# Spatial gating phase: projection tiles issued ahead, gate values copied in halves during the layer norm, scratch layout shifted to match

A Trainium2 kernel in raw Bass, reviewed for correctness before it was run.

## The reference

~~~python
import math
import jax, jax.numpy as jnp
from jax import lax
import numpy as np
D_MODEL = 1024
BATCH = 1
SEQ = 1024
DEPTH = 2
CHUNK = 64
SSD_HEADS = 16
SSD_HEAD_DIM = 64
SSD_INNER = SSD_HEADS * SSD_HEAD_DIM
SSD_GROUPS = 2
SSD_STATE = 128
SSD_CONV = 4
SSD_CHUNK = CHUNK
SSD_CONV_DIM = SSD_INNER + 2 * SSD_GROUPS * SSD_STATE
SGU_BLOCK = 128
SGU_GROUPS = 8
SGU_WIDTH = 1024
SGU_GROUP_DIM = SGU_WIDTH // SGU_GROUPS
EVEN_IN = SSD_INNER + SSD_CONV_DIM + SSD_HEADS + 2 * SGU_WIDTH
EVEN_MIX = SSD_INNER + SGU_WIDTH
DIFF_HEADS = 8
DIFF_HEAD_DIM = 64
DIFF_V_DIM = 2 * DIFF_HEAD_DIM
DIFF_QK = DIFF_HEADS * 2 * DIFF_HEAD_DIM
Q_BLOCK = 128
D_FF = 4 * D_MODEL
DEEPNORM_ALPHA = (2 * DEPTH) ** 0.25
DEEPNORM_BETA = (8 * DEPTH) ** -0.25
N_EVEN = (DEPTH + 1) // 2
N_ODD = DEPTH // 2
LN_EPS = 1e-5
kernel_name = 'hybrid_ssd_sgu_diffattn_deepnorm'
def layer_norm(x, g, b):
    xf = x.astype(jnp.float32)
    mu = jnp.mean(xf, axis=-1, keepdims=True)
    var = jnp.mean(jnp.square(xf - mu), axis=-1, keepdims=True)
    y = (xf - mu) * lax.rsqrt(var + LN_EPS) * g.astype(jnp.float32) + b.astype(jnp.float32)
    return y.astype(x.dtype)
def rms_norm(x, w):
    xf = x.astype(jnp.float32)
    y = xf * lax.rsqrt(jnp.mean(jnp.square(xf), axis=-1, keepdims=True) + LN_EPS)
    return (y * w.astype(jnp.float32)).astype(x.dtype)
def causal_dwconv(x, w, b):
    c = x.shape[-1]
    y = lax.conv_general_dilated(x, w[:, None, :].astype(x.dtype), window_strides=(1,),
                                 padding=[(SSD_CONV - 1, 0)],
                                 dimension_numbers=('NWC', 'WIO', 'NWC'),
                                 feature_group_count=c)
    return y + b.astype(x.dtype)
def ssd_chunked_scan(x, dt, a, bm, cm):
    bsz, s, h, p = x.shape
    L = SSD_CHUNK
    nc = s // L
    g = SSD_GROUPS
    hg = h // g
    n = bm.shape[-1]
    xdt = (x * dt[..., None]).reshape(bsz, nc, L, g, hg, p)
    da = (dt * a).reshape(bsz, nc, L, g, hg)
    bm = bm.reshape(bsz, nc, L, g, n)
    cm = cm.reshape(bsz, nc, L, g, n)
    a_cs = jnp.cumsum(da, axis=2)
    causal = jnp.tril(jnp.ones((L, L), dtype=bool))
    seg = a_cs[:, :, :, None] - a_cs[:, :, None, :]
    decay = jnp.exp(jnp.where(causal[None, None, :, :, None, None], seg, -jnp.inf))
    cb = jnp.einsum('bctgn,bcsgn->bctsg', cm, bm)
    y_diag = jnp.einsum('bctsgh,bcsghp->bctghp', cb[..., None] * decay, xdt)
    state_decay = jnp.exp(a_cs[:, :, -1:] - a_cs)
    chunk_states = jnp.einsum('bclgn,bclgh,bclghp->bcghpn', bm, state_decay, xdt)
    chunk_decay = jnp.exp(a_cs[:, :, -1])
    def step(state, inp):
        s_c, d_c = inp
        return d_c[..., None, None] * state + s_c, state
    h0 = jnp.zeros((bsz, g, hg, p, n), jnp.float32)
    _, prev = lax.scan(step, h0, (jnp.moveaxis(chunk_states, 1, 0), jnp.moveaxis(chunk_decay, 1, 0)))
    prev = jnp.moveaxis(prev, 0, 1)
    y_off = jnp.einsum('bctgn,bcghpn,bctgh->bctghp', cm, prev, jnp.exp(a_cs))
    return (y_diag + y_off).reshape(bsz, s, h, p)
def ssd_mixer(z, xbc, dt_raw, conv_w, conv_b, dt_bias, a_log, d_skip, norm_w):
    bsz, s, _ = z.shape
    f32 = jnp.float32
    xbc = jax.nn.silu(causal_dwconv(xbc, conv_w, conv_b))
    xs, bm, cm = jnp.split(xbc, [SSD_INNER, SSD_INNER + SSD_GROUPS * SSD_STATE], axis=-1)
    xs = xs.astype(f32).reshape(bsz, s, SSD_HEADS, SSD_HEAD_DIM)
    bm = bm.astype(f32).reshape(bsz, s, SSD_GROUPS, SSD_STATE)
    cm = cm.astype(f32).reshape(bsz, s, SSD_GROUPS, SSD_STATE)
    dt = jax.nn.softplus(dt_raw.astype(f32) + dt_bias.astype(f32))
    a = -jnp.exp(a_log.astype(f32))
    y = ssd_chunked_scan(xs, dt, a, bm, cm) + xs * d_skip.astype(f32)[:, None]
    y = y.reshape(bsz, s, SSD_INNER) * jax.nn.silu(z.astype(f32))
    yg = y.reshape(bsz, s, SSD_GROUPS, SSD_INNER // SSD_GROUPS)
    yg = yg * lax.rsqrt(jnp.mean(jnp.square(yg), axis=-1, keepdims=True) + LN_EPS)
    y = yg.reshape(bsz, s, SSD_INNER) * norm_w.astype(f32)
    return y.astype(z.dtype)
def sgu_mixer(proj, ln_g, ln_b, w_s, b_s):
    bsz, s, _ = proj.shape
    u, v = jnp.split(jax.nn.gelu(proj, approximate=False), 2, axis=-1)
    v = layer_norm(v, ln_g, ln_b)
    nb = s // SGU_BLOCK
    v = v.reshape(bsz, nb, SGU_BLOCK, SGU_GROUPS, SGU_GROUP_DIM)
    cpos = jnp.arange(SGU_BLOCK) // CHUNK
    mask = cpos[:, None] >= cpos[None, :]
    w = jnp.where(mask[None], w_s, jnp.zeros_like(w_s))
    mixed = jnp.einsum('gts,bnsgc->bntgc', w, v) + b_s.T[None, None, :, :, None]
    return u * mixed.reshape(bsz, s, SGU_WIDTH)
def alibi_slopes(n_heads):
    return jnp.exp2(-8.0 * jnp.arange(1, n_heads + 1, dtype=jnp.float32) / n_heads)
def diff_attention(x, w_qkv, lq1, lk1, lq2, lk2, subln_w, w_out, lambda_init):
    bsz, s, _ = x.shape
    f32 = jnp.float32
    qkv = x @ w_qkv
    q, k, v = jnp.split(qkv, [DIFF_QK, 2 * DIFF_QK], axis=-1)
    q = q.reshape(bsz, s, DIFF_HEADS, 2, DIFF_HEAD_DIM)
    k = k.reshape(bsz, s, DIFF_HEADS, 2, DIFF_HEAD_DIM)
    v = v.reshape(bsz, s, DIFF_HEADS, DIFF_V_DIM)
    lam = (jnp.exp(jnp.sum(lq1.astype(f32) * lk1.astype(f32)))
           - jnp.exp(jnp.sum(lq2.astype(f32) * lk2.astype(f32))) + lambda_init)
    slopes = alibi_slopes(DIFF_HEADS)
    nb = s // Q_BLOCK
    qb = jnp.moveaxis(q.reshape(bsz, nb, Q_BLOCK, DIFF_HEADS, 2, DIFF_HEAD_DIM), 1, 0)
    k_pos = jnp.arange(s)
    scale = DIFF_HEAD_DIM ** -0.5
    def block(args):
        q_i, i = args
        q_pos = i * Q_BLOCK + jnp.arange(Q_BLOCK)
        sc = jnp.einsum('bqhmd,bkhmd->bhmqk', q_i, k, preferred_element_type=f32) * scale
        dist = jnp.abs(q_pos[:, None] - k_pos[None, :]).astype(f32)
        allowed = (k_pos[None, :] // CHUNK) <= (q_pos[:, None] // CHUNK)
        bias = jnp.where(allowed[None], -slopes[:, None, None] * dist[None], -jnp.inf)
        pr = jax.nn.softmax(sc + bias[None, :, None], axis=-1)
        attn = pr[:, :, 0] - lam * pr[:, :, 1]
        return jnp.einsum('bhqk,bkhe->bqhe', attn.astype(v.dtype), v)
    o = lax.map(block, (qb, jnp.arange(nb)))
    o = jnp.moveaxis(o, 0, 1).reshape(bsz, s, DIFF_HEADS, DIFF_V_DIM)
    o = rms_norm(o, subln_w) * (1.0 - lambda_init)
    return o.reshape(bsz, s, DIFF_HEADS * DIFF_V_DIM) @ w_out
def setup_inputs(seed: int = 0) -> dict:
    key = jax.random.key(seed)
    ks = jax.random.split(key, 28)
    f32 = jnp.float32
    def nrm(k, shape, sd):
        return sd * jax.random.normal(k, shape, f32)
    x = jax.random.normal(ks[0], (BATCH, SEQ, D_MODEL), f32)
    even_w_in = nrm(ks[1], (N_EVEN, D_MODEL, EVEN_IN), D_MODEL ** -0.5)
    even_conv_w = nrm(ks[2], (N_EVEN, SSD_CONV, SSD_CONV_DIM), SSD_CONV ** -0.5)
    even_conv_b = nrm(ks[3], (N_EVEN, SSD_CONV_DIM), 0.01)
    dt0 = jnp.exp(jax.random.uniform(ks[4], (N_EVEN, SSD_HEADS), f32, math.log(1e-3), math.log(1e-1)))
    even_dt_bias = dt0 + jnp.log(-jnp.expm1(-dt0))
    even_a_log = jnp.log(jax.random.uniform(ks[5], (N_EVEN, SSD_HEADS), f32, 1.0, 16.0))
    even_d = 1.0 + nrm(ks[6], (N_EVEN, SSD_HEADS), 0.1)
    even_ssd_norm_w = 1.0 + nrm(ks[7], (N_EVEN, SSD_INNER), 0.02)
    even_sgu_ln_g = 1.0 + nrm(ks[8], (N_EVEN, SGU_WIDTH), 0.02)
    even_sgu_ln_b = nrm(ks[9], (N_EVEN, SGU_WIDTH), 0.02)
    even_sgu_w = nrm(ks[10], (N_EVEN, SGU_GROUPS, SGU_BLOCK, SGU_BLOCK), 0.5 * SGU_BLOCK ** -0.5)
    even_sgu_b = 1.0 + nrm(ks[11], (N_EVEN, SGU_GROUPS, SGU_BLOCK), 0.02)
    even_w_out = nrm(ks[12], (N_EVEN, EVEN_MIX, D_MODEL), EVEN_MIX ** -0.5 * DEEPNORM_BETA)
    w_qk = nrm(ks[13], (N_ODD, D_MODEL, 2 * DIFF_QK), D_MODEL ** -0.5)
    w_v = nrm(ks[14], (N_ODD, D_MODEL, DIFF_HEADS * DIFF_V_DIM), D_MODEL ** -0.5 * DEEPNORM_BETA)
    odd_w_qkv = jnp.concatenate([w_qk, w_v], axis=-1)
    odd_lambda_q1 = nrm(ks[15], (N_ODD, DIFF_HEAD_DIM), 0.1)
    odd_lambda_k1 = nrm(ks[16], (N_ODD, DIFF_HEAD_DIM), 0.1)
    odd_lambda_q2 = nrm(ks[17], (N_ODD, DIFF_HEAD_DIM), 0.1)
    odd_lambda_k2 = nrm(ks[18], (N_ODD, DIFF_HEAD_DIM), 0.1)
    odd_subln_w = 1.0 + nrm(ks[19], (N_ODD, DIFF_V_DIM), 0.02)
    odd_w_out = nrm(ks[20], (N_ODD, DIFF_HEADS * DIFF_V_DIM, D_MODEL),
                    (DIFF_HEADS * DIFF_V_DIM) ** -0.5 * DEEPNORM_BETA)
    ln_mix_g = 1.0 + nrm(ks[21], (DEPTH, D_MODEL), 0.02)
    ln_mix_b = nrm(ks[22], (DEPTH, D_MODEL), 0.02)
    ln_ffn_g = 1.0 + nrm(ks[23], (DEPTH, D_MODEL), 0.02)
    ln_ffn_b = nrm(ks[24], (DEPTH, D_MODEL), 0.02)
    mlp_w_up = nrm(ks[25], (DEPTH, D_MODEL, D_FF), D_MODEL ** -0.5 * DEEPNORM_BETA)
    mlp_w_down = nrm(ks[26], (DEPTH, D_FF, D_MODEL), D_FF ** -0.5 * DEEPNORM_BETA)
    return {'x': x, 'even_w_in': even_w_in, 'even_conv_w': even_conv_w, 'even_conv_b': even_conv_b,
            'even_dt_bias': even_dt_bias, 'even_a_log': even_a_log, 'even_d': even_d,
            'even_ssd_norm_w': even_ssd_norm_w, 'even_sgu_ln_g': even_sgu_ln_g,
            'even_sgu_ln_b': even_sgu_ln_b, 'even_sgu_w': even_sgu_w, 'even_sgu_b': even_sgu_b,
            'even_w_out': even_w_out, 'odd_w_qkv': odd_w_qkv, 'odd_lambda_q1': odd_lambda_q1,
            'odd_lambda_k1': odd_lambda_k1, 'odd_lambda_q2': odd_lambda_q2, 'odd_lambda_k2': odd_lambda_k2,
            'odd_subln_w': odd_subln_w, 'odd_w_out': odd_w_out, 'ln_mix_g': ln_mix_g, 'ln_mix_b': ln_mix_b,
            'ln_ffn_g': ln_ffn_g, 'ln_ffn_b': ln_ffn_b, 'mlp_w_up': mlp_w_up, 'mlp_w_down': mlp_w_down}
def reference(x, even_w_in, even_conv_w, even_conv_b, even_dt_bias, even_a_log, even_d,
              even_ssd_norm_w, even_sgu_ln_g, even_sgu_ln_b, even_sgu_w, even_sgu_b, even_w_out,
              odd_w_qkv, odd_lambda_q1, odd_lambda_k1, odd_lambda_q2, odd_lambda_k2, odd_subln_w,
              odd_w_out, ln_mix_g, ln_mix_b, ln_ffn_g, ln_ffn_b, mlp_w_up, mlp_w_down):
    h = x
    split_pts = [SSD_INNER, SSD_INNER + SSD_CONV_DIM, SSD_INNER + SSD_CONV_DIM + SSD_HEADS]
    for l in range(DEPTH):
        i = l // 2
        if l % 2 == 0:
            proj = h @ even_w_in[i]
            z, xbc, dt_raw, sgu_in = jnp.split(proj, split_pts, axis=-1)
            y_a = ssd_mixer(z, xbc, dt_raw, even_conv_w[i], even_conv_b[i], even_dt_bias[i],
                            even_a_log[i], even_d[i], even_ssd_norm_w[i])
            y_b = sgu_mixer(sgu_in, even_sgu_ln_g[i], even_sgu_ln_b[i], even_sgu_w[i], even_sgu_b[i])
            mix = jnp.concatenate([y_a, y_b], axis=-1) @ even_w_out[i]
        else:
            lambda_init = 0.8 - 0.6 * math.exp(-0.3 * l)
            mix = diff_attention(h, odd_w_qkv[i], odd_lambda_q1[i], odd_lambda_k1[i],
                                 odd_lambda_q2[i], odd_lambda_k2[i], odd_subln_w[i], odd_w_out[i],
                                 lambda_init)
        h = layer_norm(DEEPNORM_ALPHA * h + mix, ln_mix_g[l], ln_mix_b[l])
        f = jnp.square(jax.nn.relu(h @ mlp_w_up[l])) @ mlp_w_down[l]
        h = layer_norm(DEEPNORM_ALPHA * h + f, ln_ffn_g[l], ln_ffn_b[l])
    return h
_drawn_inputs = setup_inputs
def setup_inputs(seed=0):
    import zlib
    import numpy as np
    out = dict(_drawn_inputs(seed))
    spreads = {}
    factors = {'even_conv_b': 8.0,
     'even_d': 3.546,
     'even_ssd_norm_w': 50.484,
     'even_sgu_ln_g': 189.415,
     'even_sgu_ln_b': 184.017,
     'even_sgu_b': 30.243,
     'odd_lambda_q1': 3.991,
     'odd_lambda_k1': 5.457,
     'odd_lambda_q2': 4.257,
     'odd_lambda_k2': 8.0,
     'odd_subln_w': 73.863}
    for name, (base, spread) in spreads.items():
        noise = np.random.default_rng([zlib.crc32(name.encode()), seed]).standard_normal(out[name].shape)
        drawn = base * np.exp(spread * noise) if base else spread * noise
        out[name] = __import__('jax').numpy.asarray(drawn.astype(out[name].dtype))
    for name, factor in factors.items():
        out[name] = (out[name] * factor).astype(out[name].dtype)
    return out
~~~

## The kernel before

This version passed the check below.

Parts that the change does not touch are left out, as marked.

~~~python
import math
from contextlib import ExitStack, contextmanager
import concourse.bass as bass
from concourse import mybir
F32 = mybir.dt.float32
F32R = mybir.dt.float32r
ALU = mybir.AluOpType
ACT = mybir.ActivationFunctionType
P = 128
D = 1024
SEQ = 1024
KT = D // P
TT = SEQ // P
HALF = 512
F_FF = 4 * D
HEADS = 16
HPT = 2
GROUPS = 2
TPG = KT // GROUPS
CONV = 4
CHUNK = 64
QK = D
SGU_G = 8
DIFF_H = 8
ALPHA = 4.0 ** 0.25
EPS = 1e-5
LAMBDA_INIT = 0.8 - 0.6 * math.exp(-0.3)
SCALE = 64 ** -0.5
NEG = -1e30
SHARED = 46400 // 4 + TT * D
COL_Z, COL_X = 0, D
COL_B = 2 * D
COL_C = COL_B + GROUPS * P
COL_DT = COL_C + GROUPS * P
COL_U = COL_DT + HEADS
COL_V = COL_U + D
N_DT, N_SSD = 0, 1
SSD_TILES = 2 + 2 * TPG
N_SGU = N_SSD + GROUPS * SSD_TILES
N_MLP0 = N_SGU + SGU_G
N_ATT = N_MLP0 + F_FF // P
N_MLP1 = N_ATT + 3 * DIFF_H
N_END = N_MLP1 + F_FF // P
Q_SSD = 0
Q_V = Q_SSD + KT
Q_SGU = Q_V + KT
Q_MLP0 = Q_SGU + SGU_G
Q_ATT = Q_MLP0 + F_FF // P
Q_MLP1 = Q_ATT + DIFF_H
Q_END = Q_MLP1 + F_FF // P
D_SSD = 0
D_SGU = D_SSD + KT // 2
D_MLP0 = D_SGU + SGU_G // 2
D_MLP1 = D_MLP0 + F_FF // P // 2
D_END = D_MLP1 + F_FF // P // 2
H_SGU = KT
H_MLP0 = H_SGU + SGU_G
H_MLP1 = H_MLP0 + F_FF // P
ROW_CW, ROW_CB, ROW_NW, ROW_SUB = 0, CONV * 12, CONV * 12 + 12, CONV * 12 + 20
ROWS = ROW_SUB + 1
SMALL = 11
DA, ACS, DT, DECAY, CHUNKDECAY = range(5)
ORDER = [7, 0, 6, 1, 5, 2, 4, 3]
BLOCKS = TT + 1
GROUP = ((0, 1, 6, 7), (2, 3, 4, 5))
UP_AT = {0: (0, 0), 1: (0, 1), 2: (1, 0), 3: (1, 1), 5: (2, 0), 7: (2, 1)}
SPLIT_AT = {1: 1, 3: 2, 5: 3}
UNITS = [(s, b) for gr in GROUP for s in gr for b in range(2)]
UNITS_AT = {0: (0, 0), 1: (0, 3), 2: (3, 6), 3: (6, 8), 4: (8, 10), 5: (10, 12), 6: (12, 14), 7: (14, 16)}
# ... lines 70 to 97 left out
def build(nc, t, out):
    with ExitStack() as ctx:
        program(nc, ctx, t, out)
def program(nc, ctx, t, out):
    def sb(name, shape, dt=F32, at=None):
        return (at or ctx).enter_context(nc.sbuf_tensor(name, shape, dt))
    def sem(name):
        return ctx.enter_context(nc.semaphore(name))
    act_hi = sb("act_hi", [P, KT, SEQ], F32R)
    act_lo = sb("act_lo", [P, KT, SEQ], F32R)
    at = ExitStack()
    ysq_sum = sb("ysq_sum", [P, GROUPS, SEQ], at=at)
    ysq_new = sb("ysq_new", [P, SEQ], at=at)
    at.close()
    hid_hi = sb("hid_hi", [P, 2, SEQ], F32R)
    hid_lo = sb("hid_lo", [P, 2, SEQ], F32R)
    wu_raw = sb("wu_raw", [P, 2, KT, P])
    wu_hi = sb("wu_hi", [P, 2, KT, P], F32R)
# ... lines 116 to 130 left out
    ostat = sb("ostat", [P, 3, TT])
    def share(*tensors, at=None):
        at = at or ctx
        return [sb(name, shape, dt, at) for name, shape, dt in tensors]
    at = ExitStack()
    big, = share(("big", [P, TT, D], F32), at=at)
    ssd_at = ExitStack()
    upper, negmask, par, parj, parf = share(
        ("upper", [P, P], F32),
        ("negmask", [P, P], F32),
        ("par", [P, TT, 5, HEADS], F32), ("parj", [P, TT, 5, HPT], F32), ("parf", [P, 8], F32), at=ssd_at)
    tmp_at = ExitStack()
    rows, d_rows, d_rep, dtT, dtb, sp, a_row, lrow = share(
        ("rows", [ROWS, P], F32), ("d_rows", [KT, 2], F32), ("d_rep", [KT, P], F32), ("dtT", [HEADS, SEQ], F32),
        ("dtb", [HEADS, 1], F32), ("sp", [P, 6, P], F32), ("a_row", [P, HEADS], F32), ("lrow", [P, 4, 64], F32),
        at=tmp_at)
    tmp_at.close()
    cT, b_tok, cb, cin, xsT, x_dt, x_dec, c_dec, mt, state = share(
        ("cT", [P, SEQ], F32), ("b_tok", [P, TT, P], F32), ("cb", [P, SEQ], F32), ("cin", [P, CONV - 1 + SEQ], F32),
        ("xsT", [P, SEQ], F32), ("x_dt", [P, TT, P], F32), ("x_dec", [P, TT, P], F32), ("c_dec", [P, SEQ], F32),
        ("mt", [P, SEQ], F32), ("state", [P, TT, P], F32), at=tmp_at)
    tmp_at.close()
    ssd_at.close()
    vgam, vbet = share(("vgam", [P, D], F32), ("vbet", [P, D], F32), at=tmp_at)
    tmp_at.close()
    u_t, v_g, ws, wsT, bs = share(("u_t", [P, SEQ], F32), ("v_g", [P, TT, P], F32), ("ws", [P, P], F32),
                                  ("wsT", [P, P], F32), ("bs", [P, P], F32), at=tmp_at)
    tmp_at.close()
    at.close()
    relu_h, sq_h, gam, bet = share(("relu_h", [P, 2, HALF], F32), ("sq_h", [P, 2, HALF], F32),
                                   ("gam", [P, D], F32), ("bet", [P, D], F32), at=at)
    at.close()
    q_hi, q_lo, k_hi, k_lo, v_hi, v_lo, pt_hi, pt_lo = share(
        *[(f"{x}_{y}", [P, SEQ], F32R) for x in "qk" for y in ("hi", "lo")],
        *[(f"{x}_{y}", [P, TT, P], F32R) for x in ("v", "pt") for y in ("hi", "lo")], at=at)
    tab, e01 = share(("tab", [P, SEQ], F32), ("e01", [P, 2, BLOCKS * P], F32), at=at)
    at.close()
    sb("shared", [P, SHARED - TT * D])
    acc = sb("acc", [P, TT, D])
    qs = ((q_hi, q_lo), (hid_hi[:, 1, :], hid_lo[:, 1, :]))
    ks = ((k_hi, k_lo), (wd_hi[:, 1, :], wd_lo[:, 1, :]))
    vT = wd_raw[:, 1, :]
    osq = wd_raw[:, 1, 0:HALF]
    up_ps = [ctx.enter_context(nc.psum_tensor(f"up_ps{i}", [P, SEQ], F32)) for i in range(2)]
    dn_ps = [ctx.enter_context(nc.psum_tensor(f"dn_ps{i}", [P, SEQ], F32)) for i in range(2)]
    x_in = [sem(f"x_in{i}") for i in range(4)]
    small_in = sem("small_in")
    consts = sem("consts")
# ... lines 179 to 198 left out
    ln_std = sem("ln_std")
    ln_done = sem("ln_done")
    dve_step = sem("dve_step")
    act_step = sem("act_step")
# ... lines 203 to 290 left out
    def ln_load(eng, number, gname, bname, l):
        eng.wait_ge(ln_done, TT * number)
        eng.dma_start(gam[:, :], t[gname][l].partition_broadcast(P)).then_inc(ln_in, 16)
        eng.dma_start(bet[:, :], t[bname][l].partition_broadcast(P)).then_inc(ln_in, 16)
# ... lines 295 to 313 left out
    def _(sp_):
# ... lines 315 to 319 left out
        for i in range(4):
            sp_.dma_start(big[:, 2 * i:2 * i + 2, :], x_tok[:, 2 * i:2 * i + 2, :]).then_inc(x_in[i], 16)
        load(Index(N_DT), w_in, COL_DT)
        for g in range(GROUPS):
# ... lines 324 to 329 left out
        with sp_.Fori(0, SGU_G // 2) as i:
            for u in range(2):
                load(Index(N_SGU + u, i * 2, i), w_in, (i * 2 + u) * P + COL_U)
        mlp_load(sp_, load, 0, N_MLP0)
        with sp_.Fori(0, DIFF_H // 2) as i:
            for u in range(2):
                for c in range(3):
                    load(Index(N_ATT + 3 * u + c, i * 6, i * 3), w_qkv, (i * 2 + (u + c * QK // P)) * P)
        mlp_load(sp_, load, 1, N_MLP1)
        for s in range(TT):
            sp_.wait_ge(ln_done, TT * 4 + s + 1)
            sp_.dma_start(out_tok[:, s, :], acc[:, s, :]).then_inc(out_sent, 16)
        sp_.wait_ge(out_sent, 16 * TT)
    @block.gpsimd
    def _(pool):
        def strip(q, w, row):
            if q.at >= 2:
                pool.wait_ge(wd_split, q.count(-1))
            pool.dma_start(wd_raw[:, q.slot], w[bass.ds(row, P), :]).then_inc(wd_in[q.slot], 16)
        small = [
            (rows[ROW_CW:ROW_CB], t["even_conv_w"][0].rearrange("k (t p) -> (k t) p", p=P)),
# ... lines 351 to 359 left out
        for dst, src in small:
            pool.dma_start(dst, src).then_inc(small_in, 16)
        nc.gpsimd.memset(ident[:, :], 0.0).then_inc(consts, 1)
        nc.gpsimd.memset(upper[:, :], 1.0).then_inc(consts, 1)
        nc.gpsimd.memset(negmask[:, :], 0.0).then_inc(consts, 1)
        nc.gpsimd.memset(ones[:, :], 1.0).then_inc(consts, 1)
        pool.wait_ge(consts, 4)
        nc.gpsimd.affine_select(out=ident[:, :], in_=ident[:, :], compare_op=ALU.not_equal, fill=1.0, base=0,
                                pattern=[[-1, P]], channel_multiplier=1).then_inc(consts, 1)
        for m, fill in ((upper, 0.0), (negmask, NEG)):
            nc.gpsimd.affine_select(out=m[:, :], in_=m[:, :], compare_op=ALU.is_ge, fill=fill, base=0,
                                    pattern=[[1, P]], channel_multiplier=-1).then_inc(consts, 1)
        for j in range(2):
            strip(Index(Q_SSD + j), w_out0, j * P)
        sq_step = Chain(pool, pool_step)
        sq_step(nc.gpsimd.memset(ysq_sum[:, :, :], 0.0))
        for g in range(GROUPS):
            with sq_step.loop(TPG, 2) as j:
                pool.wait_ge(yg_ready, Index(g * TPG, j).count(1))
                y = big[:, bass.ds(j + g * TPG, 1), :].squeeze(1)
                sq_step(nc.gpsimd.tensor_tensor(ysq_new[:, :], y, y, ALU.mult))
                sq_step(nc.gpsimd.tensor_tensor(ysq_sum[:, g, :], ysq_sum[:, g, :], ysq_new[:, :], ALU.add))
        pool.wait_ge(rms_ready, 1)
        pool.dma_start(acc[:, :, :], x_tok).then_inc(acc_in, 16)
        pool.dma_start(vgam[:, :], t["even_sgu_ln_g"][0].partition_broadcast(P)).then_inc(ln_in, 16)
        pool.dma_start(vbet[:, :], t["even_sgu_ln_b"][0].partition_broadcast(P)).then_inc(ln_in, 16)
        for j in range(2, KT):
            strip(Index(Q_SSD + j), w_out0, j * P)
        for b in range(2):
            for kp in range(KT // 2):
                q = Q_V + b * (KT // 2) + kp
                pool.wait_ge(wd_split, q - 1)
                pool.dma_start(halves(wd_raw[:, q % 2]),
                               w_in[2 * kp * P:2 * (kp + 1) * P, COL_V + b * HALF:COL_V + (b + 1) * HALF]
                               .rearrange("(k p) n -> p k n", p=P)).then_inc(wd_in[q % 2], 16)
        pool.wait_ge(ln_done, TT)
        with pool.Fori(0, SGU_G // 2) as i:
            for u in range(2):
                g = i * 2 + u
                pool.dma_start(ws[:, :], t["even_sgu_w"][0].rearrange("g t s -> (g t) s")[bass.ds(g * P, P), :]
                               ).then_inc(g_in, 16)
                pool.dma_start(bs[0:1, :], t["even_sgu_b"][0][bass.ds(g, 1), :]).then_inc(g_in, 16)
                nc.gpsimd.tensor_copy(v_g[:, :, :], big[:, :, bass.ds(g * P, P)]).then_inc(vg_ready, 1)
                strip(Index(Q_SGU + u, i * 2, i), w_out0, i * 2 * P + (D + u * P))
                pool.wait_ge(mix_done, g + 1)
        ln_load(pool, 1, "ln_mix_g", "ln_mix_b", 0)
        mlp_strips(pool, strip, 0, Q_MLP0)
        nc.gpsimd.iota(tab[:, :], pattern=[[-1, SEQ]], base=SEQ - P, channel_multiplier=1,
                       allow_small_or_imprecise_dtypes=True).then_inc(tab_iota, 1)
        ln_load(pool, 2, "ln_ffn_g", "ln_ffn_b", 0)
        def att_strip(q, row):
            pool.wait_ge(wd_split, q.count(0))
            pool.dma_start(wd_raw[:, 0], w_out1[bass.ds(row, P), :]).then_inc(wd_in[q.slot], 16)
        with pool.Fori(0, DIFF_H // 2) as i:
            for u in range(2):
                att_strip(Index(Q_ATT + u, i * 2, i), i * 2 * P + u * P)
        pool.wait_ge(du_done, 2 * TT * DIFF_H)
        pool.wait_ge(wd_split, Q_MLP1)
        ln_load(pool, 3, "ln_mix_g", "ln_mix_b", 1)
        mlp_strips(pool, strip, 1, Q_MLP1)
        ln_load(pool, 4, "ln_ffn_g", "ln_ffn_b", 1)
    @block.tensor
    def _(pe):
        mm = nc.tensor.matmul
        def three(ps, hi, lo, mhi, mlo, start, stop):
            mm(ps, hi, mhi, start=start, stop=False)
            mm(ps, hi, mlo, start=False, stop=False)
            return mm(ps, lo, mhi, start=False, stop=stop)
        def up(n):
            pe.wait_ge(wu_split, n.count(1))
            for b in range(2):
# ... lines 431 to 437 left out
        def down(d, width, q, h):
            pe.wait_ge(wd_split, q.count(width))
            for s in range(TT):
                if 8 * d.at + s >= 2:
                    pe.wait_ge(dn_free, d.count(s - 1, TT))
                for c in range(width):
# ... lines 444 to 446 left out
                    for st, mv in ((hid_hi, wd_hi), (hid_hi, wd_lo), (hid_lo, wd_hi)):
                        for b in range(2):
                            cut = slice(b * HALF, (b + 1) * HALF)
                            last = mm(dn_ps[s % 2][:, cut], st[:, row, tok], mv[:, w, cut],
                                      start=(c == 0 and (st, mv) == (hid_hi, wd_hi)),
                                      stop=(c == width - 1 and st is hid_lo))
                last.then_inc(dn_done, 1)
        def transposes(src, number):
            for x, s in enumerate(ln_order(number)):
# ... lines 456 to 459 left out
                else:
                    pe.wait_ge(ln_done, TT * number + x + 1)
                for k in range(KT):
                    last = nc.tensor.transpose(up_ps[x % 2][:, k * P:(k + 1) * P], src[:, s, k * P:(k + 1) * P],
# ... lines 464 to 466 left out
        pe.wait_ge(consts, 7)
        transposes(big, 0)
        pe.wait_ge(small_in, 16 * SMALL)
        nc.tensor.transpose(dn_ps[0][:, 0:ROWS], rows[:, :], ident[0:ROWS, 0:ROWS])
# ... lines 471 to 484 left out
        def feature_tile(g, j, more):
            J = Index(g * TPG, j)
# ... lines 487 to 511 left out
            for head in range(HPT):
                if head and more:
                    up(xn + 2)
                pe.wait_ge(mc_ready, J.count(head + 1, HPT))
                hs = slice(head * 64, (head + 1) * 64)
                for c in range(TT):
                    cut = slice(c * P, (c + 1) * P)
                    if c:
                        mm(up_ps[0][hs, cut], state[:, c, hs], c_dec[:, cut], start=True, stop=False,
                           skip_group_check=True)
                    last = mm(up_ps[0][hs, cut], x_dt[:, c, hs], mt[:, cut], start=(c == 0), stop=True,
                              skip_group_check=True)
                last.then_inc(y_done, 1)
        up(Index(N_SSD))
        for g in range(GROUPS):
            n = N_SSD + g * SSD_TILES
            if g:
                pe.wait_ge(y_read, 5 * g)
            up(Index(n + 1))
            pe.wait_ge(silu_done, 6 * g + 1)
            if g == 0:
# ... lines 533 to 539 left out
            last.then_inc(bt_done, 1)
            up(Index(n + 2))
            turns = TPG - g
            with pe.Fori(0, turns) as j:
                feature_tile(g, j, True)
            if g:
                feature_tile(g, turns, False)
        for g in range(GROUPS):
            pe.wait_ge(pool_step, 1 + 2 * TPG * (g + 1))
# ... lines 549 to 554 left out
            down(Index(D_SSD + m), 2, Index(Q_SSD + 2 * m), Index(2 * m))
        pe.wait_ge(dn_free, TT * D_SGU)
        for b in range(2):
            for kp in range(KT // 2):
                q = Q_V + b * (KT // 2) + kp
                pe.wait_ge(wd_split, q + 1)
                for kk in range(2):
                    k = 2 * kp + kk
                    cut = slice(kk * HALF, (kk + 1) * HALF)
                    for s in range(TT):
                        if b and k == 0:
                            pe.wait_ge(v_evac, s + 1)
                        tok = slice(s * P, (s + 1) * P)
                        ps = (up_ps, dn_ps)[s // 4][s % 4 // 2][:, (s % 2) * HALF:(s % 2 + 1) * HALF]
                        last = three(ps, act_hi[:, k, tok], act_lo[:, k, tok], wd_hi[:, q % 2, cut],
                                     wd_lo[:, q % 2, cut], k == 0, k == KT - 1)
                        if k == KT - 1:
                            last.then_inc(v_done, 1)
                if k < KT - 1:
                    last.then_inc(v_piece, 1)
        pe.wait_ge(v_evac, 2 * TT)
        with pe.Fori(0, SGU_G // 2) as i:
            for u in range(2):
                g = Index(u, i * 2)
                up(Index(N_SGU + u, i * 2, i))
                pe.wait_ge(g_in, g.count(32, 32))
                if u:
                    pe.wait_ge(uy_ready, g.count(0))
                else:
                    pe.wait_ge(dn_free, Index(D_SGU, i).count(0, TT))
                nc.tensor.transpose(dn_ps[0][:, 0:P], ws[:, :], ident[:, :]).then_inc(ws_t, 1)
                for b in range(2):
                    mm(dn_ps[1][:, b * HALF:(b + 1) * HALF].rearrange("p (c t) -> p c t", t=P), ones[0:1, :],
                       bs[0:1, :].unsqueeze(1).broadcast_to([1, HALF // P, P]), start=True, stop=False,
                       skip_group_check=True)
                pe.wait_ge(ws_ready, g.count(1))
                pe.wait_ge(vg_ready, g.count(1))
                for b in range(TT):
                    last = mm(dn_ps[1][:, b * P:(b + 1) * P], v_g[:, b, :], wsT[:, :], start=False, stop=True,
                              skip_group_check=True)
                last.then_inc(mix_done, 1)
            down(Index(D_SGU, i), 2, Index(Q_SGU, i * 2, i), Index(H_SGU, i * 2))
        def mlp(n0, q0, d0, h0):
            with pe.Fori(0, F_FF // P // 2) as i:
                for u in range(2):
                    up(Index(n0 + u, i * 2, i))
                down(Index(d0, i), 2, Index(q0, i * 2, i), Index(h0, i * 2))
        transposes(acc, 1)
        mlp(N_MLP0, Q_MLP0, D_MLP0, H_MLP0)
        transposes(acc, 2)
        pt_ps, o_ps = up_ps[0][:, 0:HALF], up_ps[0][:, HALF:SEQ]
        fill_ps, unit_ps = up_ps[1][:, 0:HALF], up_ps[1][:, HALF:SEQ]
        def up_half(n, b):
            if b == 0:
                pe.wait_ge(wu_split, n.count(1))
            pe.wait_ge(up_free, n.count(b, 2))
            for k in range(KT):
                last = three(fill_ps, wu_hi[:, n.slot, k, :], wu_lo[:, n.slot, k, :],
                             act_hi[:, k, b * HALF:(b + 1) * HALF], act_lo[:, k, b * HALF:(b + 1) * HALF],
                             k == 0, k == KT - 1)
            last.then_inc(up_done, 1)
        def scores(parity, k):
            s = ORDER[k]
            width = (s + 1) * P
# ... lines 619 to 626 left out
        def units(H, at, to):
            for x in range(at, to):
                s, b = UNITS[x]
                pe.wait_ge(du_free, H.count(x, 2 * TT)) if H.at or x else None
                for st, mv in ((hid_hi, wd_hi), (hid_hi, wd_lo), (hid_lo, wd_hi)):
                    last = mm(unit_ps, st[:, 0, s * P:(s + 1) * P], mv[:, 0, b * HALF:(b + 1) * HALF],
                              start=(mv is wd_hi and st is hid_hi), stop=(st is hid_lo))
                last.then_inc(du_done, 1)
        def sums_of_squares(H, gr):
# ... lines 636 to 640 left out
        def head(H, parity, n, down, more):
            prev = H + -1
            for k in range(TT):
                s = ORDER[k]
                K = k
                if k < TT - 1 or more:
                    pe.wait_ge(s_biased, H.count(K + 1, TT))
                    if k == TT - 1:
# ... lines 649 to 730 left out
    def _(act):
        fn = nc.scalar.activation
        def round_up_weights(n):
            act.wait_ge(wu_in[n.slot], n.filled())
            if n.at >= 2:
# ... lines 736 to 782 left out
        for g in range(GROUPS):
# ... lines 784 to 789 left out
            conv_in(Index(n + 1), Index(6 * g + 1))
            round_up_weights(Index(n + 3))
            silu_conv(Index(6 * g + 1), cT[:, :])
            act.wait_ge(bt_done, g + 1)
            fn(b_tok[:, :, :], eight(dn_ps[0]), ACT.Copy).then_inc(bt_evac, 1)
            def feature_tile(j, more):
                J = Index(g * TPG, j)
# ... lines 797 to 799 left out
                silu_conv(conv, xsT[:, :])
                round_up_weights(xn + 2)
                for b in range(2):
                    act.wait_ge(up_done, (xn + 1).count(b + 1, 2))
                    fn(big[:, bass.ds(j + g * TPG, 1), b * HALF:(b + 1) * HALF],
                       up_ps[0][:, b * HALF:(b + 1) * HALF].unsqueeze(1), ACT.Silu).then_inc(up_free, 1)
                for head in range(HPT):
# ... lines 807 to 813 left out
                    fn(c_dec[:, :], dn_ps[1 - head][:, :], ACT.Exp).then_inc(cexp_done, 1)
                if more:
                    round_up_weights(xn + 3)
            turns = TPG - g
            with act.Fori(0, turns) as j:
                feature_tile(j, True)
            if g:
                feature_tile(turns, False)
        act.wait_ge(rms_var, 1)
        fn(rms[:, :, :], rms[:, :, :], ACT.Sqrt).then_inc(rms_std, 1)
        for c in range(2):
            round_strip(Index(Q_SSD + c))
        for m in range(KT // 2):
            if m:
                act.wait_ge(dn_done, TT * (D_SSD + m))
            for c in range(2):
                j = 2 * m + c
                if m:
                    round_strip(Index(Q_SSD + j))
                fn(hid_hi[:, c, :], big[:, j, :], ACT.Copy, scale=feat[:, ROW_NW + j:ROW_NW + j + 1]
                   ).then_inc(hid_rounded, 1)
            if m == 0:
                act.wait_ge(acc_in, 16)
                for s in range(TT):
                    fn(acc[:, s, :], acc[:, s, :], ACT.Copy, scale=ALPHA).then_inc(acc_ready, 1)
        def v_out(b):
            for s in range(TT):
                act.wait_ge(v_done, b * TT + s + 1)
                ps = (up_ps, dn_ps)[s // 4][s % 4 // 2][:, (s % 2) * HALF:(s % 2 + 1) * HALF]
                fn(big[:, s, b * HALF:(b + 1) * HALF], ps, ACT.Gelu).then_inc(v_evac, 1)
        for p in range(KT):
            if p < 2:
                act.wait_ge(dn_done, TT * D_SGU)
            else:
                wait_piece(act, p - 2)
            if p == KT // 2 + 1:
                v_out(0)
            round_strip(Index(Q_V + p))
        v_out(1)
        for s in range(TT):
            deviation(0, s)
        with act.Fori(0, SGU_G // 2) as i:
            for u in range(2):
                n = Index(N_SGU + u, i * 2, i)
                h = Index(KT + u, i * 2)
                round_up_weights(n + 1)
                act.wait_ge(dn_done, Index(D_SGU, i).count(0, TT))
                round_strip(Index(Q_SGU + u, i * 2, i))
                act.wait_ge(hid_ready, h.count(0))
                for b in range(2):
                    act.wait_ge(up_done, n.count(b + 1, 2))
                    fn(u_t[:, b * HALF:(b + 1) * HALF], up_ps[n.slot][:, b * HALF:(b + 1) * HALF], ACT.Gelu
                       ).then_inc(up_free, 1)
                act.wait_ge(uy_ready, Index(u, i * 2).count(1))
                fn(hid_hi[:, u, :], u_t[:, :], ACT.Copy).then_inc(hid_rounded, 1)
        def mlp(n0, q0, d0, h0, l):
            def turn(i, last):
                for u in range(2):
                    n = Index(n0 + u, i * 2, i)
                    h = Index(h0 + u, i * 2)
                    tile = Index(l * (F_FF // P) + u, i * 2)
                    if not (last and u):
                        round_up_weights(n + 1)
                    act.wait_ge(dn_done, Index(d0, i).count(0, TT))
                    round_strip(Index(q0 + u, i * 2, i))
                    act.wait_ge(hid_ready, h.count(0))
                    for b in range(2):
                        cut = slice(b * HALF, (b + 1) * HALF)
                        act.wait_ge(up_done, n.count(b + 1, 2))
                        fn(relu_h[:, b, :], up_ps[n.slot][:, cut], ACT.Relu).then_inc(up_free, 1)
                        act.wait_ge(up_free, n.count(b + 1, 2))
                        fn(hid_hi[:, u, cut], relu_h[:, b, :], ACT.Square).then_inc(sq_rounded, 1)
            turns = F_FF // P // 2
            with act.Fori(0, turns - l) as i:
                turn(i, False)
            if l:
                turn(turns - 1, True)
        def norm(number):
            for x in range(TT):
                deviation(number, x)
            if number < 4:
                for x, s in enumerate(ln_order(number)):
                    round_act(number, x)
                    fn(acc[:, s, :], acc[:, s, :], ACT.Copy, scale=ALPHA).then_inc(acc_ready, 1)
        norm(1)
        mlp(N_MLP0, Q_MLP0, D_MLP0, H_MLP0, 0)
        norm(2)
        pt_ps, o_ps = up_ps[0][:, 0:HALF], up_ps[0][:, HALF:SEQ]
        fill_ps = up_ps[1][:, 0:HALF]
        def half_out(n, c, b, parity):
# ... lines 904 to 917 left out
        def deviations(H):
            act.wait_ge(os_ready, H.count(1))
            fn(ostat[:, 1, :], ostat[:, 1, :], ACT.Sqrt).then_inc(os_std, 1)
        def head(H, parity, n, down, more):
            prev = H + -1
            for k in range(TT):
                w = ORDER[k] + 1
                def last_blocks():
                    if w > 4:
                        act.wait_ge(ptb_done, H.count(k // 2 + 1, 4))
                        fn(pt_hi[:, 4:w, :], four(pt_ps)[:, 0:w - 4, :], ACT.Copy).then_inc(ptb_rounded, 1)
                if k and more and k - 1 in UP_AT:
                    half_out(n, *UP_AT[k - 1], 1 - parity)
                if k == 0:
# ... lines 932 to 981 left out
    def _(dve):
        ts, tt, stt = nc.vector.tensor_scalar, nc.vector.tensor_tensor, nc.vector.scalar_tensor_tensor
        step = Chain(dve, dve_step)
        def split_up_weights(n):
            dve.wait_ge(wu_rounded, n.count(1))
            tt(wu_lo[:, n.slot], wu_raw[:, n.slot], wu_hi[:, n.slot], ALU.subtract).then_inc(wu_split, 1)
# ... lines 988 to 997 left out
        def variance(number, x, src, first=0):
# ... lines 999 to 1003 left out
            step(nc.vector.bn_aggr(m[:, 0:2], stats[:, s].rearrange("p b c -> p (b c)")))
            ts(m[:, 2:3], m[:, 1:2], EPS, None, ALU.add).then_inc(ln_var, 1)
        def add_down(d, scale=None, norm=None):
            for s in range(TT):
                dve.wait_ge(dn_done, d.count(s + 1, TT))
# ... lines 1009 to 1018 left out
            if norm:
                dve.wait_ge(dn_free, d.count(TT, TT))
                variance(norm, TT - 1, acc)
        def norm(number, src, gain, bias):
            dve.wait_ge(ln_in, 32 * (number + 1))
            for x, s in enumerate(ln_order(number)):
# ... lines 1025 to 1027 left out
                step(stt(src[:, s, :], src[:, s, :], m[:, 0:1], gain[:, :], ALU.subtract, ALU.mult))
                stt(src[:, s, :], src[:, s, :], m[:, 3:4], bias[:, :], ALU.mult, ALU.add).then_inc(ln_done, 1)
                if x and 0 < number < 4:
                    split_act(number, x - 1)
# ... lines 1032 to 1048 left out
        dve.wait_ge(sp_act, 1)
        ts(one_e, e, 1.0, None, ALU.add).then_inc(sp_dve, 1)
        dve.wait_ge(sp_dve, 1)
        step(ts(rest, one_e, -1.0, None, ALU.add))
# ... lines 1053 to 1085 left out
        def tile_heads(first):
            nc.vector.tensor_copy(parj[:, :, :, :], par[:, :, :, bass.ds(first, HPT)]).then_inc(parj_ready, 1)
        dve.wait_ge(par_ready, 2)
        tile_heads(0)
        step(nc.vector.memset(cin[:, 0:CONV - 1], 0.0))
        for g in range(GROUPS):
# ... lines 1092 to 1103 left out
            def feature_tile(j, more):
                J = Index(g * TPG, j)
# ... lines 1106 to 1111 left out
                for head in range(HPT):
# ... lines 1113 to 1138 left out
                    else:
                        decay_products(J, 1)
                if more:
                    tile_heads(j * HPT + (g * TPG + 1) * HPT)
                    split_up_weights(xn + 3)
                dve.wait_ge(y_done, J.count(HPT, HPT))
                stt(xsT[:, :], xsT[:, :], parf[:, 5:6], up_ps[0][:, :], ALU.mult, ALU.add).then_inc(y_read, 1)
                dve.wait_ge(y_read, J.count(g + 2))
                dve.wait_ge(up_free, (xn + 1).count(2, 2))
                y = big[:, bass.ds(j + g * TPG, 1), :].squeeze(1)
                tt(y, y, xsT[:, :], ALU.mult).then_inc(yg_ready, 1)
            turns = TPG - g
            with step.loop(turns, 11) as j:
                feature_tile(j, True)
            if g:
                feature_tile(turns, False)
        dve.wait_ge(ysq_used, 1)
        ts(rms[:, :, :].rearrange("p g s -> p (g s)"), dn_ps[0][:, 0:GROUPS * TT], 1.0 / (TPG * P), EPS,
           ALU.mult, ALU.add).then_inc(rms_var, 1)
        dve.wait_ge(rms_std, 1)
        nc.vector.reciprocal(rms[:, :, :], rms[:, :, :]).then_inc(rms_ready, 1)
        dve.wait_ge(rms_ready, 1)
        for m in range(KT // 2):
            for c in range(2):
                j = 2 * m + c
                split_strip(Index(Q_SSD + j))
                dve.wait_ge(hid_rounded, j + 1)
                stt(hid_lo[:, c, :], big[:, j, :], feat[:, ROW_NW + j:ROW_NW + j + 1], hid_hi[:, c, :],
                    ALU.mult, ALU.subtract).then_inc(hid_ready, 1)
            if m == 0:
                dve.wait_ge(acc_ready, TT)
            add_down(Index(D_SSD + m), lambda s: rms[:, m // 2, s:s + 1])
        for p in range(KT):
            split_strip(Index(Q_V + p))
            if p > KT // 2:
                for s in range((p - 5) * 3, min((p - 4) * 3, TT)):
                    dve.wait_ge(v_evac, s + 1)
                    half_stats(s, 0, big)
        for s in range(TT):
            dve.wait_ge(v_evac, TT + s + 1)
            variance(0, s, big, 1)
        norm(0, big, vgam, vbet)
        step(nc.vector.memset(wsT[64:P, 0:64], 0.0))
        def sgu(i, norm):
            for u in range(2):
                n = Index(N_SGU + u, i * 2, i)
                g = Index(u, i * 2)
                split_up_weights(n + 1)
                split_strip(Index(Q_SGU + u, i * 2, i))
                dve.wait_ge(ws_t, g.count(1))
                nc.vector.tensor_copy(wsT[0:64, :], dn_ps[0][0:64, 0:P])
                nc.vector.tensor_copy(wsT[64:P, 64:P], dn_ps[0][64:P, 64:P]).then_inc(ws_ready, 1)
                dve.wait_ge(up_free, n.count(2, 2))
                dve.wait_ge(mix_done, g.count(1))
                tt(u_t[:, :], u_t[:, :], dn_ps[1][:, :], ALU.mult).then_inc(uy_ready, 1)
                dve.wait_ge(hid_rounded, Index(KT + u, i * 2).count(1))
                tt(hid_lo[:, u, :], u_t[:, :], hid_hi[:, u, :], ALU.subtract).then_inc(hid_ready, 1)
            add_down(Index(D_SGU, i), norm=norm)
        with dve.Fori(0, SGU_G // 2 - 1) as i:
            sgu(i, None)
        sgu(SGU_G // 2 - 1, 1)
        norm(1, acc, gam, bet)
        def mlp(n0, q0, d0, l):
            dve.wait_ge(acc_ready, TT * (1 + n0_round[n0]))
            def turn(i, last=False):
                for u in range(2):
                    n = Index(n0 + u, i * 2, i)
                    tile = Index(l * (F_FF // P) + u, i * 2)
                    if not (last and u and l):
                        split_up_weights(n + 1)
                    split_strip(Index(q0 + u, i * 2, i))
                    for b in range(2):
# ... lines 1211 to 1216 left out
                    ins.then_inc(hid_ready, 1)
                add_down(Index(d0, i), norm=2 + 2 * l if last else None)
            turns = F_FF // P // 2
            with dve.Fori(0, turns - 1) as i:
                turn(i)
            turn(turns - 1, last=True)
        n0_round = {N_MLP0: 1, N_MLP1: 3}
        mlp(N_MLP0, Q_MLP0, D_MLP0, 0)
        norm(2, acc, gam, bet)
        dve.wait_ge(tab_iota, 1)
        step(ts(e01[:, 0, 0:SEQ], tab[:, :], -0.5 / SCALE, None, ALU.mult))
        step(stt(tab[:, :], tab[:, :], 0.5 / SCALE, e01[:, 0, 0:SEQ], ALU.mult, ALU.min))
        step(nc.vector.memset(tab[0:64, SEQ - 64:SEQ], NEG))
        pt_ps, o_ps = up_ps[0][:, 0:HALF], up_ps[0][:, HALF:SEQ]
        fill_ps, unit_ps = up_ps[1][:, 0:HALF], up_ps[1][:, HALF:SEQ]
        def half_out(n, H, c, b, parity):
            cut = slice(b * HALF, (b + 1) * HALF)
# ... lines 1234 to 1240 left out
        def biased(H, k):
# ... lines 1242 to 1244 left out
            for m in range(2):
                last = nc.vector.tensor_tensor_reduce(e01[:, m, ebuf(ORDER[k])], dn_ps[m][:, 0:w], tab[:, SEQ - w:SEQ],
                                                      1.0, -3e38, ALU.add, ALU.max, cols[:, m:m + 1])
            last.then_inc(s_biased, 1)
            dve.wait_ge(s_biased, H.count(k + 1, TT))
            ts(cols[:, 2:4], cols[:, 0:2], -SCALE, None, ALU.mult).then_inc(negmax, 1)
        def combine(H, k, parity):
            s = ORDER[k]
# ... lines 1253 to 1285 left out
        def split_att_strip(H):
            dve.wait_ge(wd_rounded, Index(Q_ATT + H.at, H.off).count(1))
            tt(wd_lo[:, 0], wd_raw[:, 0], wd_hi[:, 0], ALU.subtract).then_inc(wd_split, 1)
        def head(H, parity, n, down, more):
            prev = H + -1
            for k in range(TT):
# ... lines 1292 to 1374 left out
_INS = ['x', 'even_w_in', 'even_conv_w', 'even_conv_b', 'even_dt_bias', 'even_a_log', 'even_d', 'even_ssd_norm_w',
# ... lines 1376 to 1378 left out
def kernel(**inputs):
# ... lines 1380 to 1384 left out
    for name in _INS:
        a = np.ascontiguousarray(inputs[name])
        arrays[f"in_{name}"] = a
        aps[name] = nc.dram_tensor(f"in_{name}", a.shape, mybir.dt.from_np(a.dtype), kind="ExternalInput").ap()
    out = nc.dram_tensor("out", arrays["in_x"].shape, F32, kind="ExternalOutput").ap()
# ... lines 1390 to 1393 left out
~~~

## The change

The change keeps the tensor engine busy while the gating layer norm runs. The first two u-projection tiles are issued before the gating loop, and each later one follows the mix two tiles earlier, so weight rounding and splitting move ahead by one tile. Pool prefetches the gate weights and bias before the norm ends and copies `v_g` in two halves as `ln_done` reaches 4 and 8. A spacer, `under_vbet`, keeps `v_g` off the `vbet` bytes that the norm is still reading.

~~~diff
--- before.py
+++ after.py
@@ -152,10 +152,11 @@
     tmp_at.close()
     ssd_at.close()
     vgam, vbet = share(("vgam", [P, D], F32), ("vbet", [P, D], F32), at=tmp_at)
     tmp_at.close()
-    u_t, v_g, ws, wsT, bs = share(("u_t", [P, SEQ], F32), ("v_g", [P, TT, P], F32), ("ws", [P, P], F32),
-                                  ("wsT", [P, P], F32), ("bs", [P, P], F32), at=tmp_at)
+    u_t, _, v_g, ws, wsT, bs = share(
+        ("u_t", [P, SEQ], F32), ("under_vbet", [P, D], F32), ("v_g", [P, TT, P], F32), ("ws", [P, P], F32),
+        ("wsT", [P, P], F32), ("bs", [P, P], F32), at=tmp_at)
     tmp_at.close()
     at.close()
     relu_h, sq_h, gam, bet = share(("relu_h", [P, 2, HALF], F32), ("sq_h", [P, 2, HALF], F32),
                                    ("gam", [P, D], F32), ("bet", [P, D], F32), at=at)
@@ -391,17 +392,19 @@
                 pool.wait_ge(wd_split, q - 1)
                 pool.dma_start(halves(wd_raw[:, q % 2]),
                                w_in[2 * kp * P:2 * (kp + 1) * P, COL_V + b * HALF:COL_V + (b + 1) * HALF]
                                .rearrange("(k p) n -> p k n", p=P)).then_inc(wd_in[q % 2], 16)
-        pool.wait_ge(ln_done, TT)
         with pool.Fori(0, SGU_G // 2) as i:
             for u in range(2):
                 g = i * 2 + u
                 pool.dma_start(ws[:, :], t["even_sgu_w"][0].rearrange("g t s -> (g t) s")[bass.ds(g * P, P), :]
                                ).then_inc(g_in, 16)
                 pool.dma_start(bs[0:1, :], t["even_sgu_b"][0][bass.ds(g, 1), :]).then_inc(g_in, 16)
-                nc.gpsimd.tensor_copy(v_g[:, :, :], big[:, :, bass.ds(g * P, P)]).then_inc(vg_ready, 1)
                 strip(Index(Q_SGU + u, i * 2, i), w_out0, i * 2 * P + (D + u * P))
+                for b in range(2):
+                    pool.wait_ge(ln_done, TT // 2 * (b + 1))
+                    nc.gpsimd.tensor_copy(v_g[:, 4 * b:4 * b + 4, :], big[:, 4 * b:4 * b + 4, bass.ds(g * P, P)]
+                                          ).then_inc(vg_ready, 1)
                 pool.wait_ge(mix_done, g + 1)
         ln_load(pool, 1, "ln_mix_g", "ln_mix_b", 0)
         mlp_strips(pool, strip, 0, Q_MLP0)
         nc.gpsimd.iota(tab[:, :], pattern=[[-1, SEQ]], base=SEQ - P, channel_multiplier=1,
@@ -572,12 +575,13 @@
                             last.then_inc(v_done, 1)
                 if k < KT - 1:
                     last.then_inc(v_piece, 1)
         pe.wait_ge(v_evac, 2 * TT)
-        with pe.Fori(0, SGU_G // 2) as i:
+        for u in range(2):
+            up(Index(N_SGU + u))
+        def sgu(i, more):
             for u in range(2):
                 g = Index(u, i * 2)
-                up(Index(N_SGU + u, i * 2, i))
                 pe.wait_ge(g_in, g.count(32, 32))
                 if u:
                     pe.wait_ge(uy_ready, g.count(0))
                 else:
@@ -587,14 +591,19 @@
                     mm(dn_ps[1][:, b * HALF:(b + 1) * HALF].rearrange("p (c t) -> p c t", t=P), ones[0:1, :],
                        bs[0:1, :].unsqueeze(1).broadcast_to([1, HALF // P, P]), start=True, stop=False,
                        skip_group_check=True)
                 pe.wait_ge(ws_ready, g.count(1))
-                pe.wait_ge(vg_ready, g.count(1))
+                pe.wait_ge(vg_ready, g.count(2, 2))
                 for b in range(TT):
                     last = mm(dn_ps[1][:, b * P:(b + 1) * P], v_g[:, b, :], wsT[:, :], start=False, stop=True,
                               skip_group_check=True)
                 last.then_inc(mix_done, 1)
+                if more:
+                    up(Index(N_SGU + 2 + u, i * 2, i))
             down(Index(D_SGU, i), 2, Index(Q_SGU, i * 2, i), Index(H_SGU, i * 2))
+        with pe.Fori(0, SGU_G // 2 - 1) as i:
+            sgu(i, True)
+        sgu(SGU_G // 2 - 1, False)
         def mlp(n0, q0, d0, h0):
             with pe.Fori(0, F_FF // P // 2) as i:
                 for u in range(2):
                     up(Index(n0 + u, i * 2, i))
@@ -848,16 +857,19 @@
                 wait_piece(act, p - 2)
             if p == KT // 2 + 1:
                 v_out(0)
             round_strip(Index(Q_V + p))
+        round_up_weights(Index(N_SGU + 1))
         v_out(1)
         for s in range(TT):
             deviation(0, s)
-        with act.Fori(0, SGU_G // 2) as i:
+        act.wait_ge(ln_done, TT)
+        def sgu(i, more):
             for u in range(2):
                 n = Index(N_SGU + u, i * 2, i)
                 h = Index(KT + u, i * 2)
-                round_up_weights(n + 1)
+                if more or u == 0:
+                    round_up_weights(n + 2)
                 act.wait_ge(dn_done, Index(D_SGU, i).count(0, TT))
                 round_strip(Index(Q_SGU + u, i * 2, i))
                 act.wait_ge(hid_ready, h.count(0))
                 for b in range(2):
@@ -865,8 +877,11 @@
                     fn(u_t[:, b * HALF:(b + 1) * HALF], up_ps[n.slot][:, b * HALF:(b + 1) * HALF], ACT.Gelu
                        ).then_inc(up_free, 1)
                 act.wait_ge(uy_ready, Index(u, i * 2).count(1))
                 fn(hid_hi[:, u, :], u_t[:, :], ACT.Copy).then_inc(hid_rounded, 1)
+        with act.Fori(0, SGU_G // 2 - 1) as i:
+            sgu(i, True)
+        sgu(SGU_G // 2 - 1, False)
         def mlp(n0, q0, d0, h0, l):
             def turn(i, last):
                 for u in range(2):
                     n = Index(n0 + u, i * 2, i)
@@ -1173,8 +1188,9 @@
             if p > KT // 2:
                 for s in range((p - 5) * 3, min((p - 4) * 3, TT)):
                     dve.wait_ge(v_evac, s + 1)
                     half_stats(s, 0, big)
+        split_up_weights(Index(N_SGU + 1))
         for s in range(TT):
             dve.wait_ge(v_evac, TT + s + 1)
             variance(0, s, big, 1)
         norm(0, big, vgam, vbet)
@@ -1182,9 +1198,10 @@
         def sgu(i, norm):
             for u in range(2):
                 n = Index(N_SGU + u, i * 2, i)
                 g = Index(u, i * 2)
-                split_up_weights(n + 1)
+                if norm is None or u == 0:
+                    split_up_weights(n + 2)
                 split_strip(Index(Q_SGU + u, i * 2, i))
                 dve.wait_ge(ws_t, g.count(1))
                 nc.vector.tensor_copy(wsT[0:64, :], dn_ps[0][0:64, 0:P])
                 nc.vector.tensor_copy(wsT[64:P, 64:P], dn_ps[0][64:P, 64:P]).then_inc(ws_ready, 1)
~~~

## The check

The check is the build for the chip, then a run in the instruction-level simulator with its race detector on. The run must end, and the outputs must be finite and agree with the reference within bounds. The ways it can end:

A. it passes
B. a data race: two accesses to the same memory (SBUF, PSUM or DRAM) that nothing orders, a PSUM bank conflict among them
C. a semaphore race: a wait that different increments can meet, or an increment or clear that is not ordered with a wait and can change what the wait sees
D. deadlock or hang: instructions wait on each other for ever, whether the build finds the cycle, the simulator stops, or the run times out
E. NaN or inf turns up in an output or on the way
F. wrong values: finite, but they differ from the reference by more than the check allows
G. a read of memory that was never written or still holds another tile's data, or an access out of bounds
H. the build refuses the kernel: no space, an operand or instruction that the hardware rules do not allow, or a check of the builder such as low-precision accumulation
I. the chip stops the program with an error

## The review, before the run

**Scratch layout (highest risk).** `big` takes bytes 0 to 32768 of the shared area, per partition. The new list puts the gating buffers after it:

- `u_t` 32768–36864
- `under_vbet` 36864–40960
- `v_g` 40960–45056
- `ws` 45056–45568
- `wsT` 45568–46080
- `bs` 46080–46592

The fixed area is `sb("shared", [P, SHARED - TT * D])`. With `SHARED = 46400 // 4 + TT * D` that is 46400 bytes, and `acc` starts right behind it. `bs` therefore runs 192 bytes into `acc`. On partition 0, `bs[0, 80:128]` and `acc[0, 0, 0:48]` are the same bytes. Before the change `bs` ended at 42496. All these sizes are multiples of 32 bytes, so padding does not rescue it. The scopes are closed and reopened, so the allocator has no reason to object.

`acc` is live here. It holds the scaled x plus the SSD contribution, and `add_down(Index(D_SGU, i), norm=norm)` accumulates into it on every turn.

**What orders the two.**

- At g=0 and g=1 the bias DMA follows the SSD accumulation. Pool's last V-piece wait on `wd_split` is met by DVE splits that come after `add_down(D_SSD + 3)`. That is ordered, but it still destroys 48 values of `acc`.
- At g=2 Pool issues `pool.dma_start(bs[0:1, :], ...)` after `pool.wait_ge(mix_done, g + 1)` with value 2, from the previous trip. The strip wait comes after this DMA.
- After the matmul that raises this same `mix_done`, PE goes on to `up` and `down(D_SGU, 0)`. DVE then reads and writes `acc[:, 0, :]` on `dn_done`.
- `g_in` is waited on by PE only, after that `down`, so no chain runs from the DMA to the DVE add or back. The write and the read-modify-write of `acc[0, 0, 0:48]` are unordered.

If this were not reported, values would be wrong. Token 0 loses part of its residual, and the bias of later groups for tokens 80–127 of a block picks up down-projection sums.

**`vgam`/`vbet` reuse.** `u_t` lies on `vgam`, and ACT now has `act.wait_ge(ln_done, TT)` before its first Gelu write. `v_g` is clear of `vbet`. Safe.

**`v_g` halves.** Each copy reads four token tiles of `big` after `ln_done` 4 or 8. This needs norm 0 to run in natural order; `ln_order` is hidden, but the reordered case should be the norm after attention. `vg_ready` rises by 2 per group and PE waits `g.count(2, 2)`, which is 2g+2. The next overwrite waits for `mix_done`. Safe.

**Projection tiles.** N_SGU is 21. PE issues 21 and 22 up front, then `N_SGU + 2 + u` for three turns, reaching 28: eight tiles. ACT and DVE handle 22 early, 23–28 in the loop, and 29 (N_MLP0) in the last call at u=0. This is the same coverage as before, each tile once.

**Deadlock.** Rounding n+2 needs the projection of n, which PE has issued two tiles earlier. The early `round_up_weights(Index(N_SGU + 1))` follows all V strips on ACT, as the split does on DVE. PE's V loop therefore gets its strips first. `up(n+2)` needs the Gelu of n, which depends on no later mix. No cycle found.

**PSUM.** The V phase uses all banks, and `pe.wait_ge(v_evac, 2 * TT)` still precedes the first `up`. `dn_ps` reuse keeps its `uy_ready` and `dn_free` waits. Safe.

**Prefetch of `ws`.** Its bytes lie on dead SSD scratch, behind the same `rms_ready` wait as the `acc` load. Safe.

**Numerics.** The arithmetic is unchanged, and the last turn as a Python integer follows a form already used on DVE.

The place that deserves the least trust is the tail of `bs` over the head of `acc`. An address-based race check should stop at the bias DMA of group 2 against the first gating `add_down`.

Chances: A 3%, B 84%, C 1%, D 2%, E 1%, F 6%, G 2%, H 1%, I 0%.

Forecast: B

## The result

The version read memory that it had not written, or went out of bounds.

~~~text
RuntimeError: Attempt to read data for sbuf tensor acc (id: 77) accessed memory that's potentially conflicting with
  - bs (line 103, 
~~~

## The repair

A later version passed the same check. Against the failing version:

~~~diff
--- before.py
+++ after.py
@@ -147,21 +147,21 @@
     tmp_at.close()
     cT, b_tok, cb, cin, xsT, x_dt, x_dec, c_dec, mt, state = share(
         ("cT", [P, SEQ], F32), ("b_tok", [P, TT, P], F32), ("cb", [P, SEQ], F32), ("cin", [P, CONV - 1 + SEQ], F32),
         ("xsT", [P, SEQ], F32), ("x_dt", [P, TT, P], F32), ("x_dec", [P, TT, P], F32), ("c_dec", [P, SEQ], F32),
         ("mt", [P, SEQ], F32), ("state", [P, TT, P], F32), at=tmp_at)
     tmp_at.close()
     ssd_at.close()
     vgam, vbet = share(("vgam", [P, D], F32), ("vbet", [P, D], F32), at=tmp_at)
     tmp_at.close()
-    u_t, _, v_g, ws, wsT, bs = share(
-        ("u_t", [P, SEQ], F32), ("under_vbet", [P, D], F32), ("v_g", [P, TT, P], F32), ("ws", [P, P], F32),
-        ("wsT", [P, P], F32), ("bs", [P, P], F32), at=tmp_at)
+    u_t, wsT, _, v_g, ws, bs = share(
+        ("u_t", [P, SEQ], F32), ("wsT", [P, P], F32), ("under_vbet", [P, D - P], F32), ("v_g", [P, TT, P], F32),
+        ("ws", [P, P], F32), ("bs", [P, P], F32), at=tmp_at)
     tmp_at.close()
     at.close()
     relu_h, sq_h, gam, bet = share(("relu_h", [P, 2, HALF], F32), ("sq_h", [P, 2, HALF], F32),
                                    ("gam", [P, D], F32), ("bet", [P, D], F32), at=at)
     at.close()
     q_hi, q_lo, k_hi, k_lo, v_hi, v_lo, pt_hi, pt_lo = share(
         *[(f"{x}_{y}", [P, SEQ], F32R) for x in "qk" for y in ("hi", "lo")],
         *[(f"{x}_{y}", [P, TT, P], F32R) for x in ("v", "pt") for y in ("hi", "lo")], at=at)
     tab, e01 = share(("tab", [P, SEQ], F32), ("e01", [P, 2, BLOCKS * P], F32), at=at)
@@ -1188,18 +1188,19 @@
             if p > KT // 2:
                 for s in range((p - 5) * 3, min((p - 4) * 3, TT)):
                     dve.wait_ge(v_evac, s + 1)
                     half_stats(s, 0, big)
         split_up_weights(Index(N_SGU + 1))
         for s in range(TT):
             dve.wait_ge(v_evac, TT + s + 1)
             variance(0, s, big, 1)
         norm(0, big, vgam, vbet)
+        dve.wait_ge(ln_done, TT)
         step(nc.vector.memset(wsT[64:P, 0:64], 0.0))
         def sgu(i, norm):
             for u in range(2):
                 n = Index(N_SGU + u, i * 2, i)
                 g = Index(u, i * 2)
                 if norm is None or u == 0:
                     split_up_weights(n + 2)
                 split_strip(Index(Q_SGU + u, i * 2, i))
                 dve.wait_ge(ws_t, g.count(1))
~~~

## Which parts matter

Each of these was run through the same check:

- only the part of the repair at lines 156 to 158 (from `u_t, _, v_g, ws, wsT, bs = share(`) of the failing version: failed with a data race ("RaceCondition: Single-core race (core 0) / WRITE(wsT) without proper synchronization with prior op READ(vbet) which is DVE instruction #542, but this WRITE is only synchronized with DVE instructions through #541. / Prior Instruction I-7771 : DVE TensorScalarPtr wait:S[dve_step]>=133 out=[dt.float32@big_set+7168:[[8192, 128], [1, 1024]]] in=[dt.float32@big_set+7168:[[8192, 128], [1, 1024]], dt.float32@moments_set+31:[[32, 128], [1, 1]], dt.float32@vbet_set:[[1024, 128], [1, 1024]]] op0=AluOpType.mult reverse0=False op1=AluOpType.add reverse1=False apply_t")
- only the part of the repair at lines 1197 to 1197 (from `step(nc.vector.memset(wsT[64:P, 0:64], 0.0))`) of the failing version: read memory that it had not written, or went out of bounds, as before

## Why

**The fault is an overlap of addresses.** The diff inserts `("under_vbet", [P, D], F32)` between `u_t` and `v_g`, and `bs` no longer fits below `acc`. Per partition, `big` takes 8 × 1024 × 4 = 32768 bytes. The gating buffers follow it:

- `u_t` 32768–36864
- `under_vbet` 36864–40960
- `v_g` 40960–45056
- `ws` 45056–45568
- `wsT` 45568–46080
- `bs` 46080–46592

The reserve `sb("shared", [P, SHARED - TT * D])` is 46400 bytes, and `acc` is allocated right behind it. The last 192 bytes of `bs` are therefore the first 192 bytes of `acc`: on partition 0, `bs[0, 80:128]` is `acc[0, 0, 0:48]`. Without the spacer `bs` ended at 42496. Nothing in the printed lines compares the end of a closed scope with the reserve, and the run got as far as a read of `acc`, so the build accepted the layout.

**Order of events.** `acc` is loaded with x, scaled by ACT and updated by the SSD `add_down` calls. Pool's last V strip waits for `wd_split` 14, which by the visible DVE order comes after those calls. Pool then issues the bias DMA for g=0, and the one for g=1 after `mix_done` reaches 1.

PE waits for both through `g_in` before it reaches the first `down(Index(D_SGU, i), ...)`. DVE's `add_down(Index(D_SGU, i), norm=norm)` follows on `dn_done`. When it reads `acc[:, 0, :]`, those bytes were last written as `bs`. The simulator refuses such a read, which fits "Attempt to read data for sbuf tensor acc" with `bs` named as the conflict. This access is ordered after both of those DMAs, so no race is needed for the failure.

**What the repair does.** Its layout lines move `wsT` into the first 512 bytes under `vbet` and shorten the spacer to `D - P`. Now `wsT` is 36864–37376, the spacer ends at 40960, `v_g` is still 40960–45056, `ws` ends at 45568 and `bs` at 46080. That is 320 bytes short of `acc`, so the overlap is gone. This is a cure, not a silencing of the check.

The new place of `wsT` costs something. The norm's last operation reads `vbet`, and `step(nc.vector.memset(wsT[64:P, 0:64], 0.0))` now writes the same bytes on the same engine. With the layout part alone, the run failed with a race between `WRITE(wsT)` and `READ(vbet)`. The added `dve.wait_ge(ln_done, TT)` orders the two.

With the wait alone, the original failure returned. The wait has nothing to do with the reported fault; it is needed only because of where the repair puts `wsT`. A larger reserve might also separate `bs` from `acc`, if the space exists (not run).

**Not settled.** The message is cut off before any instruction, and the body of `add_down` is left out. The first gating `add_down` as the refused read is an inference from the visible order. The review's second hazard, the g=2 bias DMA against the first gating add, looks unordered in the printed lines, but no run above reports it.

## On a chip

By the code, yes: the bias DMA overwrites 48 float32 values of `acc` for token 0, so their residual is replaced by bias values, and a later bias DMA may collide with the gating accumulation. This rests on the layout arithmetic and the visible order; no chip run is shown.

## The review in hindsight

The review named the cause exactly: `bs` runs 192 bytes into `acc`, with `bs[0, 80:128]` on `acc[0, 0, 0:48]`. It chose another letter, B, and gave G only 2%.

The sentence "That is ordered, but it still destroys 48 values of `acc`." is right. What went wrong came after it: the review did not ask whether the check would refuse that ordered overlap by itself, and went on to an unordered pair. It found one at g=2 and forecast that "an address-based race check should stop at the bias DMA of group 2 against the first gating `add_down`".

The question it did not ask was what first reads those bytes through `acc` after they are written through `bs`. The g=0 and g=1 DMAs both precede the first gating `add_down`, by `g_in` on PE and then `dn_done` on DVE. That read meets bytes belonging to `bs` whether or not any later DMA races, and a refusal there fits the message.

The other suspicions the review closed, among them the `vg_ready` counts, the projection tiles and the deadlock question, drew no complaint in the runs shown.

## What to carry to other kernels

When a spacer or buffer is added to a hand-packed overlay, add up the byte ends again and compare them with the reserve before the next live tensor; here the build said nothing. An overlap need not race to fail: look for the first read through one name of bytes last written through the other, since the simulator can refuse it even when the two are ordered. When a repair moves a buffer onto bytes an earlier phase still reads, order that write too, even on the same engine, as the layout-only run showed.
